# A change to a kernel

A Trainium2 kernel in raw Bass. Each change is traced through the code before it is run; then its result is given, and at the end why.

## The inputs

From the reference program:

~~~python
D_MODEL = 1024
BATCH = 1
SEQ = 512
DEPTH = 1
DEC_BATCH = 8
DEC_SEQ = 4
PAST_LEN = 4096
PAGE_SIZE = 128
SSD_INNER = D_MODEL
SSD_HEADDIM = 64
SSD_HEADS = SSD_INNER // SSD_HEADDIM
SSD_GROUPS = 2
SSD_REP = SSD_HEADS // SSD_GROUPS
SSD_STATE = 128
SSD_CONV = 4
SSD_CONV_DIM = SSD_INNER + 2 * SSD_GROUPS * SSD_STATE
CHUNK = 128
M_HEADS = 4
M_INNER = D_MODEL
M_HEADDIM = M_INNER // M_HEADS
POOL_WINDOWS = (2, 4, 8, 16)
POOL_GROUPS = len(POOL_WINDOWS)
POOL_WIDTH = D_MODEL
POOL_GW = POOL_WIDTH // POOL_GROUPS
POOL_BUF = max(POOL_WINDOWS) - 1
N_BRANCH = 3
N_EGROUPS = 4
EXP_PER_GROUP = 4
N_EXPERTS = N_EGROUPS * EXP_PER_GROUP
TOP_K = 2
D_FF_E = D_MODEL // 4
ALPHA = (2 * DEPTH) ** 0.25
BETA = (8 * DEPTH) ** -0.25
LN_EPS = 1e-5
RMS_EPS = 1e-6
_IN_SIZES = (SSD_INNER, SSD_CONV_DIM, SSD_HEADS,
             M_INNER, M_INNER, M_INNER, M_HEADS, M_HEADS, M_INNER,
             POOL_WIDTH,
             N_BRANCH * D_MODEL)
IN_DIM = sum(_IN_SIZES)
~~~

The reference program's inputs, by name, type and shape:

~~~text
x_prompt: float32 [1, 512, 1024]
x_sample: float32 [8, 4, 1024]
state_ssd: float32 [1, 8, 16, 64, 128]
state_conv: float32 [1, 8, 3, 1536]
state_mlstm_C: float32 [1, 8, 4, 256, 256]
state_mlstm_n: float32 [1, 8, 4, 256]
state_mlstm_m: float32 [1, 8, 4]
state_pool: float32 [1, 8, 15, 1024]
c_prompt: float32 [1, 1024]
c_sample: float32 [8, 1024]
w_ada_mix: float32 [1, 1024, 3072]
b_ada_mix: float32 [1, 3072]
w_in: float32 [1, 1024, 10776]
conv_w: float32 [1, 4, 1536]
conv_b: float32 [1, 1536]
ssd_A_log: float32 [1, 16]
ssd_dt_bias: float32 [1, 16]
ssd_D: float32 [1, 16]
ssd_norm_w: float32 [1, 1024]
mlstm_gate_b: float32 [1, 8]
mlstm_norm_w: float32 [1, 1024]
pool_w: float32 [1, 4, 256, 256]
pool_scale: float32 [1, 1024]
gate_b: float32 [1, 3072]
w_br_ssd: float32 [1, 1024, 1024]
w_br_mlstm: float32 [1, 1024, 1024]
w_br_pool: float32 [1, 1024, 1024]
w_out: float32 [1, 1024, 1024]
ln1_g: float32 [1, 1024]
ln1_b: float32 [1, 1024]
w_ada_ffn: float32 [1, 1024, 3072]
b_ada_ffn: float32 [1, 3072]
w_rt_group: float32 [1, 1024, 4]
b_rt_group: float32 [1, 4]
w_rt_expert: float32 [1, 1024, 16]
b_rt_expert: float32 [1, 16]
w_e_gate: float32 [1, 16, 1024, 256]
w_e_up: float32 [1, 16, 1024, 256]
w_e_down: float32 [1, 16, 256, 1024]
ln2_g: float32 [1, 1024]
ln2_b: float32 [1, 1024]
~~~

## The kernel

This version passes the check below. Parts that the changes do not touch are left out, as marked.

~~~python
from contextlib import ExitStack
import concourse.bass as bass
from concourse import mybir
F32 = mybir.dt.float32
U32 = mybir.dt.uint32
ALU = mybir.AluOpType
ACT = mybir.ActivationFunctionType
AX = mybir.AxisListType
P = 128
D = 1024
KT = D // P
TP, NSEQ, TS = 512, 8, 4
# ... lines 13 to 40 left out
def counts():
    at, groups, accs, g, a = {}, [], {}, 0, 0
    for b, (name, i) in enumerate(ORDER):
        at[name, i] = b
# ... lines 45 to 48 left out
    return at, groups + [g], accs
# ... lines 50 to 52 left out
NE = 16
XB = (2 * NT - 1) // P
NB = NE + XB
NBUF = 3
CST = {}
_at = 0
for _n, _w in (("ident", P), ("one", P), ("mean", P), ("mask", P), ("mask16", P), ("smask", 32), ("smask16", 32),
# ... lines 60 to 71 left out
def program(nc, wstream, xT, cT, cst, vec, wgate, segm, wrt, wexp, ssd0, conv0, caug0, m0, pool0, pool_raw,
            yT, ssd_p, conv_p, cm_p, mm_p, pool_p, ssd_s, conv_s, cm_s, mm_s, pool_s, pool_old,
            slots, u2rows, yrows):
    with ExitStack() as ctx:
        def sb(name, shape):
            return ctx.enter_context(nc.sbuf_tensor(name, shape, F32))
        def sem(name):
            return ctx.enter_context(nc.semaphore(name))
# ... lines 80 to 98 left out
        work = sb("work", [P, 8256])
        PS = ctx.enter_context(nc.psum_tensor("PS", [P, 8, 512], F32))
        def cc(name, rows=P):
            a, w = CST[name]
            return C[0:rows, a:a + w]
        def vv(name, i, n=1):
            a, _ = VEC[name]
            return V[:, a + i:a + i + n]
        ident, one, mean = cc("ident"), cc("one"), cc("mean")
        seqcol = cc("seqcol").rearrange("p (j t) -> p j t", j=NSEQ)
        wg = gs[:, 0, :].rearrange("p (k m) -> p k m", k=KT)
        seg0 = gs[:, 1, :]
        def carve(sizes):
            out, at = [], 0
            for n in sizes:
                out.append(work[:, at:at + n])
                at += n
            return out
        xdt, xw, Es, cbm, Bt, ytok, sT, CTm = carve([1024, 1024, 2048, 256, 256, 1024, 1024, 512])
        xs4 = sb("xs4", [P, 10, 4, 32])
        xs = xs4[:, :, 0, :]
        xsC = sb("xsC", [P, 2, 32])
        Btm = Es[:, 1024:1536].rearrange("p (q n) -> p q n", q=2)
        def s0t(g, j):
            tile, at = (0, j * 512) if g == 0 else (8, j * 512) if j < 4 else (28, (j - 4) * 512)
            return proj[:, tile:min(tile + 8, 32), :].rearrange("p a t -> p (a t)")[:, at:at + 512]
        def s0h(g, q):
            tile, at = ((0, 2048 * q), (8 + 20 * q, 0))[g]
            return proj[:, tile:min(tile + 8, 32), :].rearrange("p a t -> p (a t)")[:, at:at + 2048]
        no_rows = proj[:, 28:30, :].rearrange("p a t -> p (a t)")[:, 0:D]
        SQ = [G[:, i, :] for i in (0, 1, 4, 6)]
        cpad = merged[:].rearrange("p a t -> p (a t)")
        hist = cpad[:, 0:288].rearrange("p (i j k) -> p i j k", i=12, j=NSEQ)
        sx = cpad[:, 512:512 + 12 * 56].rearrange("p (i j k) -> p i j k", i=12, j=NSEQ)
        cin = cpad[:, 1536:1536 + 2 * NT].rearrange("p (b t) -> p b t", b=2)
        tail = cpad[:, 2720:2720 + 12 * 35].rearrange("p (i t) -> p i t", i=12)
        padP = [cpad[:, i * 1054:(i + 1) * 1054].rearrange("p (a t) -> p a t", a=2) for i in range(2)]
        padS = [cpad[:, 2108 + i * 304:2108 + (i + 1) * 304].rearrange("p (a j t) -> p a j t", a=2, j=NSEQ) for i in range(2)]
        phist = cpad[:, 3392:4352].rearrange("p (i j t) -> p i j t", i=8, j=NSEQ)
        upt = proj[:, 20:28, :]
        vaug_, kw, Em, qs, CT_, kwm_, caug_ = carve([1028, 1024, 512, 1024, 2056, 512, 2056])
        vaug = vaug_.rearrange("p (h v) -> p h v", h=4)
        CT = CT_.rearrange("p (h k v) -> p h k v", h=4, k=2)
        caug = caug_.rearrange("p (b j v) -> p b j v", b=2, j=4)
        CB = [caug[:, 0], caug[:, 1]] + [proj[:, a:a + 4, :].rearrange("p a t -> p (a t)")[:, i * 1028:(i + 1) * 1028]
                                         .rearrange("p (j v) -> p j v", j=4) for a in (8, 28) for i in range(2)]
        NCB = len(CB)
        sflat = xs4[:].rearrange("p a r t -> p (a r t)")
        hbuf, hstat = sflat[:, 0:1024], sflat[:, 1024:1088]
        scores = [kwm_[:, 0:256], kwm_[:, 256:512]]
        krep = kw.rearrange("p (i r t) -> p i r t", i=8, r=4)
        vrep = qs.rearrange("p (i r t) -> p i r t", i=8, r=4)
        vs, kws, qm_ = vaug_[:, 0:257], vaug_[:, 257:513], vaug_[:, 513:1025]
        qm = qm_.rearrange("p (k j t) -> p k j t", k=2, j=NSEQ)
        km = Em.rearrange("p (q d) -> p q d", q=2)
        nb, qss, Ems = kwm_[:, 0:257], kwm_[:, 257:321], kwm_[:, 321:353]
        pf = proj[:].rearrange("p a t -> p (a t)")
        rg = ring[:].rearrange("p r f -> p (r f)")
        E3 = [rg[:, 0:6144], pf[:, 0:6144], pf[:, 6144:12288]]
        Y3 = [pf[:, 12288 + i * 1024:12288 + (i + 1) * 1024] for i in range(3)]
# ... lines 159 to 165 stand in the diff
        zeros = ridx[:, 0:NB]
        n_further = ridx[0:1, 48 + XB:49 + XB]
        def row16(h, m=P):
            return ident[0:16, h:h + 1].to_broadcast([16, m])
        def row4(h, m=P):
            return ident[64:68, 64 + h:65 + h].to_broadcast([4, m])
        def acc(p):
            return PS[:, 2 * p:2 * p + 2, 0:HALF]
        def banks(b, n):
            return PS[:, b:b + n, :].rearrange("p b f -> p (b f)")
        def halves(t):
            return t.rearrange("p (h t) -> p h t", h=2)
        w_loaded = [sem(f"w_loaded{i}") for i in range(RING)]
        group_done = sem("group_done")
        acc_free = [sem("acc_free0"), sem("acc_free1")]
        small_loaded, x_loaded, rows_in_loaded = sem("small_loaded"), sem("x_loaded"), sem("rows_in_loaded")
        dve_step, act_step = sem("dve_step"), sem("act_step")
        ada_rows, ada_psum = sem("ada_rows"), sem("ada_psum")
        ada_ready, u_ready, gates_psum, xrow_ready, rabs_ready = (
            sem("ada_ready"), sem("u_ready"), sem("gates_psum"), sem("xrow_ready"), sem("rabs_ready"))
        rexp_ready, rw_ready, rln_ready, cumd_ready, rowexp_ready, rows_ready = (
            sem("rexp_ready"), sem("rw_ready"), sem("rln_ready"), sem("cumd_ready"), sem("rowexp_ready"),
            sem("rows_ready"))
        tok_psum, tok_ready, m_ready = sem("tok_psum"), sem("tok_ready"), sem("m_ready")
        conv_x, conv_tail, conv_in_loaded, conv_pre, conv_silu, z_silu = (
            sem(n) for n in ("conv_x", "conv_tail", "conv_in_loaded", "conv_pre", "conv_silu", "z_silu"))
        ssd_xb, ssd_bc, ssd_bt, ssd_seg, ssd_exp, ssd_w, ssd_yp, ssd_ytok, ssd_st, ssd_stdone, ssd_yTp, ssd_out = (
            sem(n) for n in ("ssd_xb", "ssd_bc", "ssd_bt", "ssd_seg", "ssd_exp", "ssd_w", "ssd_yp", "ssd_ytok",
                             "ssd_st", "ssd_stdone", "ssd_yTp", "ssd_out"))
        ssd_masks, s0_loaded, ssd_upd, ssd_updone = sem("ssd_masks"), sem("s0_loaded"), sem("ssd_upd"), sem("ssd_updone")
        sq_ready, ssq_psum, sd_ready, br_ready, gate_ready, gate_used = (
            sem("sq_ready"), sem("ssq_psum"), sem("sd_ready"), sem("br_ready"), sem("gate_ready"), sem("gate_used"))
        evac_qk, og_ready = sem("evac_qk"), sem("og_ready")
        ml_kv, ml_sc, ml_va, ml_d, ml_exp, ml_w, ml_qs, ml_num, ml_h, ml_sd, ml_hn, ml_hT, ml_out = (
            sem(n) for n in ("ml_kv", "ml_sc", "ml_va", "ml_d", "ml_exp", "ml_w", "ml_qs", "ml_num", "ml_h",
                             "ml_sd", "ml_hn", "ml_hT", "ml_out"))
        ml_st, ml_stdone, ml_upd, ml_updone, ml_rows, ml_rep, ml_inter, ml_nb = (
            sem(n) for n in ("ml_st", "ml_stdone", "ml_upd", "ml_updone", "ml_rows", "ml_rep", "ml_inter", "ml_nb"))
        caug_moved = [sem(f"caug_moved{i}") for i in range(NCB)]
        up_copied, phist_loaded, pool_step, pool_d, evac_pool, xr_loaded, r_ready = (
            sem(n) for n in ("up_copied", "phist_loaded", "pool_step", "pool_d", "evac_pool", "xr_loaded", "r_ready"))
        xs_ready, rep_psum = sem("xs_ready"), sem("rep_psum")
        ln_mu, ln_cen, ln_sq, ln_var, ln_sd, ln_norm, ln_done = (
            sem(n) for n in ("ln_mu", "ln_cen", "ln_sq", "ln_var", "ln_sd", "ln_norm", "ln_done"))
        u2_ready, rt_psum, rt_d, rt_e, rt_dd, rt_e2 = (
            sem(n) for n in ("u2_ready", "rt_psum", "rt_d", "rt_e", "rt_dd", "rt_e2"))
        ohs_ready, cnt_psum, cnt_used, pos_ready, list_zeroed, list_written, list_loaded, u2p, u2r_ready, u2_stored = (
            sem(n) for n in ("ohs_ready", "cnt_psum", "cnt_used", "pos_ready", "list_zeroed", "list_written", "list_loaded", "u2p",
                             "u2r_ready", "u2_stored"))
# ... lines 215 to 222 stand in the diff
            sem(n) for n in ("moe_ready", "moeT_psum", "moeT_ready", "zero_ready", "r2_ready"))
        rows_zeroed, cT_loaded = sem("rows_zeroed"), sem("cT_loaded")
        y_out, out_tile, rtT_psum, rtT_ready = sem("y_out"), sem("out_tile"), sem("rtT_psum"), sem("rtT_ready")
        stored = sem("stored")
        block = ctx.enter_context(nc.Block())
        @block.sync
        def _(sp):
            sp.dma_start(cTs[:], cT).then_inc(cT_loaded, 16)
            for i in range(RING):
                sp.dma_start(ring[:, i, :], wstream[i]).then_inc(w_loaded[i], 16)
                if i == 0:
                    sp.dma_start(C[:], cst).then_inc(small_loaded, 16)
                    sp.dma_start(V[:], vec).then_inc(small_loaded, 16)
            for b in range(RING, NBLOCKS):
                sp.wait_ge(group_done, GROUPS[b - RING + 1])
                sp.dma_start(ring[:, b % RING, :], wstream[b]).then_inc(w_loaded[b % RING], 16)
            sp.wait_ge(group_done, GROUPS[NBLOCKS])
            def expert_block(b, it=None):
                i = b % NBUF
                if b < NE:
                    src = wexp[b] if it is None else wexp[bass.ds(it * NBUF + b, 1)].rearrange("o p c -> (o p) c")
                else:
                    e = sp.value_load(ridx[0:1, 48 + b - NE:49 + b - NE], min_val=0, max_val=NE - 1)
                    src = wexp[bass.ds(e, 1)].rearrange("o p c -> (o p) c")
                sp.dma_start(E3[i], src).then_inc(e_loaded[i], 16)
            def result_block(b, it=None):
                v = b + 1
                sp.wait_ge(y_ready, v if it is None else it * NBUF + v)
                dst = yrows.rearrange("(p b) d -> p b d", b=NB)
                dst = dst[:, b, :] if it is None else dst[:, bass.ds(it * NBUF + b, 1), :].rearrange("p o d -> p (o d)")
                sp.dma_start(dst, Y3[b % NBUF]).then_inc(y_stored[b % NBUF], 16)
            expert_block(0)
            sp.wait_ge(ln_done, KT)
            for b in range(1, NBUF):
                expert_block(b)
            turns = (NE - NBUF) // NBUF
            with sp.Fori(0, turns) as it:
                for b in range(NBUF, 2 * NBUF):
                    sp.wait_ge(y_psum, it * NBUF + (b - NBUF + 1))
                    expert_block(b, it)
                    result_block(b - NBUF, it)
            for b in range((turns + 1) * NBUF, NE):
                sp.wait_ge(y_psum, b - NBUF + 1)
                expert_block(b)
                result_block(b - NBUF)
            for b in range(NE - NBUF, NE):
                result_block(b)
            sp.wait_ge(pos_ready, 1)
            further = sp.value_load(n_further, min_val=0, max_val=XB)
            with sp.If(further > 0):
                for b in range(NE, NB):
                    if b >= NE + NBUF:
                        sp.wait_ge(y_psum, b - NBUF + 1)
                    expert_block(b)
                    if b >= NE + NBUF:
                        result_block(b - NBUF)
                for b in range(NB - NBUF, NB):
                    result_block(b)
            for i in range(0, KT, 2):
                sp.wait_ge(ln_done, KT + i + 2)
# ... lines 283 to 285 left out
        def _(pool):
# ... lines 287 to 399 left out
            def rows_block(b):
                if b >= NBUF:
                    pool.wait_ge(xt_psum, b - NBUF + 1)
# ... lines 403 to 421 left out
        def _(pe):
            mm = nc.tensor.matmul
# ... lines 424 to 427 left out
            def dense_part(name, i, rhs, mi, first, last_):
                b, a = AT[name, i], ACCS[name, i]
                if first == 0:
                    wait_block(b)
                    pe.wait_ge(acc_free[mi], a // 2 + 1)
                for kt in range(first, last_):
                    for h in range(2):
                        last = mm(acc(mi)[:, h, :], wblk(b % RING, kt, mi), rhs[:, kt, h * HALF:(h + 1) * HALF],
# ... lines 436 to 449 left out
            def ada_block(n):
# ... lines 451 to 454 left out
                for r in range(2):
                    for j in range(4):
                        kt = 2 * j + r
                        last = mm(PS[32 * j:32 * j + 32, 4 + n % 2, 0:256], cTs[:, kt, :],
# ... lines 459 to 461 left out
            def ada_fold(n):
                pe.wait_ge(ada_rows, n + 1)
                pe.wait_ge(small_loaded, 32)
                for m in range(2):
                    last = mm(PS[:, 7, (2 * n + m) * 9:(2 * n + m + 1) * 9], arow[:, n % 2, m * P:(m + 1) * P], cc("fold")[:, 0:9],
# ... lines 467 to 476 left out
            for h in range(2):
                for kt in range(KT):
                    last = mm(PS[0:68, 4 + h, 0:HALF], wg[:, kt, :], uT[:, kt, h * HALF:(h + 1) * HALF],
# ... lines 480 to 486 left out
            for c, (t0, L) in enumerate(CHUNKS):
                for i, (g, r0, n) in enumerate(((6, 0, 16), (2, 0, 16), (3, 0, 16), (4, 0, 16),
                                                (1, 64, 4), (5, 64, 4), (0, 64, 4), (6, 64, 4))):
                    bank, col = (6, c * 64 + 16 * i) if i < 4 else (7, c * 16 + 4 * (i - 4))
                    nc.tensor.transpose(PS[0:L, bank, col:col + n], G[r0:r0 + n, g, t0:t0 + L],
                                        ident[r0:r0 + n, r0:r0 + n])
            mm(PS[:, 6, 320:512], one[0:16, :], G[0:16, 1, 0:192], start=True, stop=True)
            mm(PS[:, 7, 80:128], one[64:68, :], G[64:68, 2, 0:48], start=True, stop=True).then_inc(tok_psum, 1)
            for i in range(4, 6):
                if i == 5:
                    pe.wait_ge(tok_ready, 3)
                    mm(PS[:, 6, 0:80], cc("rep", 32), tg[0:32, 4, :], start=True, stop=True).then_inc(rep_psum, 1)
# ... lines 499 to 504 left out
            def ssd_in(s):
# ... lines 506 to 510 left out
                for i in range(4):
                    nc.tensor.transpose(PS[:, 4, i * P:(i + 1) * P], proj[:, 4 * g + i, cols], ident)
                nc.tensor.transpose(PS[:, 5, 0:P], proj[:, 8 + g, cols], ident)
                mm(PS[:, 5, 256:256 + P], proj[:, 8 + g, cols], proj[:, 10 + g, cols],
                   start=True, stop=True).then_inc(ssd_xb, 1)
            def ssd_rows(s):
# ... lines 517 to 520 left out
                for h in range(8):
                    last = mm(banks(6, 2)[:, h * P:(h + 1) * P], row16(8 * g + h), G[0:16, 2, cols],
                              start=True, stop=True)
                last.then_inc(ssd_bc, 1)
            def ssd_mid(s):
# ... lines 526 to 528 left out
                for h in range(8 * g, 8 * g + 8):
                    last = mm(PS[:, 4, (h - 8 * g) * 64:(h - 8 * g + 1) * 64], Es[:, h * P:(h + 1) * P],
                              xdt[:, h * 64:(h + 1) * 64], start=True, stop=True)
                if c:
                    last = mm(PS[:, 7, :], proj[:, 10 + g, cols], sT[:, g * 512:(g + 1) * 512],
# ... lines 534 to 536 left out
                mm(PS[:, 5, :], Bt[:, g * P:(g + 1) * P], xw[:, g * 512:(g + 1) * 512],
                   start=True, stop=True).then_inc(ssd_st, 1)
            def ssd_back(s):
                _, g = STEPS[s]
                pe.wait_ge(ssd_ytok, s + 1)
                for i in range(4):
                    last = nc.tensor.transpose(PS[:, 6, i * P:(i + 1) * P],
                                               ytok[:, (4 * g + i) * P:(4 * g + i + 1) * P], ident)
                last.then_inc(ssd_yTp, 1)
            def pool_linear(n0, n1):
# ... lines 547 to 549 left out
                for n in range(n0, n1):
# ... lines 551 to 553 left out
                    for k in range(2):
                        for h in range(2):
                            last = mm(acc(n % 2)[:, h, :], ring[:, b0 % RING, (g * 2 + k) * 256 + m * P:(g * 2 + k) * 256 + m * P + P],
# ... lines 557 to 587 left out
            for i in range(8):
                nc.tensor.transpose(banks(4, 2)[:, i * P:(i + 1) * P], four(i), ident)
            pe.wait_ge(ssd_out, NS)
            for g in range(2):
                nc.tensor.transpose(PS[:, 6, g * P:(g + 1) * P], four(8 + g), ident)
            for g in range(2):
                last = mm(PS[0:L, 6, 256 + g * L:256 + (g + 1) * L], xs[:, 8 + g, :], xsC[:, g, :],
                          start=True, stop=True)
            last.then_inc(ssd_xb, 1)
            for h in range(16):
                last = mm(PS[0:L, 7, h * L:(h + 1) * L], row16(h, L), G[0:16, 2, cols], start=True, stop=True)
# ... lines 599 to 601 left out
            for h in range(16):
                mm(banks(4, 2)[0:L, h * 64:(h + 1) * 64], Es[0:L, h * L:(h + 1) * L], xdt[0:L, h * 64:(h + 1) * 64],
# ... lines 604 to 607 left out
            for g in range(2):
                for q in range(2):
                    for r in range(4):
                        j = 4 * q + r
                        last = mm(PS[32 * r:32 * r + 32, 6 + g, :], CTm[:, (g * NSEQ + j) * 32:(g * NSEQ + j) * 32 + 32],
# ... lines 613 to 616 left out
            for i in range(8):
                last = mm(PS[:, 4, i * L:(i + 1) * L], ytok[:, i * P:(i + 1) * P], cc("fold"), start=True, stop=True)
# ... lines 619 to 621 left out
            def sample_update(n):
# ... lines 623 to 625 left out
                for r in range(4):
                    last = mm(PS[:, 4 + r, :], Btm[32 * r:32 * r + 32, q, g * P:(g + 1) * P],
# ... lines 628 to 638 left out
            for kt in range(KT):
                pe.wait_ge(sq_ready, kt + 1)
                for h in range(2):
                    last = mm(PS[:, 4 + h, 0:HALF], mean, SQ[kt % 4][:, h * HALF:(h + 1) * HALF], start=kt == 0, stop=kt == KT - 1)
# ... lines 643 to 662 left out
            def ml_front(s):
# ... lines 664 to 668 left out
                for i in range(4):
                    nc.tensor.transpose(PS[:, 4, i * P:(i + 1) * P], proj[:, qkv_tile(8 + 4 * g + i), cols], ident)
                for i in range(4):
                    last = nc.tensor.transpose(PS[:, 5, i * P:(i + 1) * P], proj[:, qkv_tile(16 + 4 * g + i), cols], ident)
                last.then_inc(ml_kv, 1)
                for r in range(2):
                    for j in range(2):
                        last = mm(PS[:, 7, (2 * r + j) * P:(2 * r + j + 1) * P], row4(2 * g + j),
                                  G[64:68, 3 + 2 * r, cols], start=True, stop=True)
                last.then_inc(ml_rows, 1)
            def ml_scores(s):
# ... lines 680 to 683 left out
                for j in range(2):
                    for k in range(2):
                        t = 2 * (2 * g + j) + k
                        last = mm(PS[:, 6, j * P:(j + 1) * P], proj[:, qkv_tile(8 + t), cols], proj[:, t, cols],
                                  start=k == 0, stop=k == 1)
                last.then_inc(ml_sc, 1)
            def ml_mid(s):
# ... lines 691 to 694 left out
                for j in range(2):
                    h = 2 * g + j
                    last = mm(PS[:, 4 + j, 0:257], Em[:, h * P:(h + 1) * P], vaug[:, h, :], start=True, stop=c == 0)
                    if c:
                        for k in range(2):
                            last = mm(PS[:, 4 + j, 0:257], qs[:, (2 * h + k) * P:(2 * h + k + 1) * P], CT[:, h, k, :],
                                      start=False, stop=k == 1)
                last.then_inc(ml_num, 1)
            def ml_states(s, j):
                h = 2 * STEPS[s][1] + j
                for k in range(2):
                    if j:
                        pe.wait_ge(ml_upd, 4 * s + k + 1)
                    mm(PS[:, 6 + k, 0:257], kw[:, h * 256 + k * P:h * 256 + (k + 1) * P], vaug[:, h, :],
                       start=True, stop=True).then_inc(ml_st, 1)
            def ml_back(s):
# ... lines 711 to 713 left out
                for i in range(4):
                    last = nc.tensor.transpose(PS[:, 6, i * P:(i + 1) * P],
                                               hbuf[:, (4 * g + i) * P:(4 * g + i + 1) * P], ident)
# ... lines 717 to 732 left out
            def sample_head(h):
# ... lines 734 to 737 left out
                for k in range(2):
                    nc.tensor.transpose(PS[:, 4, k * P:(k + 1) * P], krep[:, 2 * h + k].rearrange("p r t -> p (r t)"), ident)
                for k in range(2):
                    last = nc.tensor.transpose(PS[:, 6, k * P:(k + 1) * P], vrep[:, 2 * h + k].rearrange("p r t -> p (r t)"), ident)
                last.then_inc(ml_kv, 1)
                mm(PS[0:L, 5, L:2 * L], row4(h, L), G[64:68, 3, cols], start=True, stop=True)
                mm(PS[:, 5, 2 * L:3 * L], row4(h), G[64:68, 5, cols], start=True, stop=True)
                for k in range(2):
                    last = mm(PS[0:L, 5, 0:L], krep[:, 2 * h + k, 0, :], proj[:, 2 * h + k, cols], start=k == 0, stop=k == 1)
# ... lines 747 to 751 left out
                mm(PS[0:L, 4, 0:257], Ems[0:L, :], vs[0:L, :], start=True, stop=False)
                for q in range(4):
                    i, k, jh = 4 * h + q, q // 2, q % 2
                    pe.wait_ge(caug_moved[i % NCB], 32 * (i // NCB) + 16)
                    for r in range(4):
                        last = mm(PS[32 * r:32 * r + 32, 4, 0:257], qm[:, k, 4 * jh + r, :], CB[i % NCB][:, r, :],
# ... lines 758 to 760 left out
                    for r in range(4):
# ... lines 762 to 764 left out
                        mm(PS[:, 5 + m % 3, 0:257], km[32 * r:32 * r + 32, jh, k * P:(k + 1) * P], vs[32 * r:32 * r + 32, :],
# ... lines 766 to 769 left out
                mm(PS[0:L, 4, 0:257], cc("fold"), nb, start=True, stop=True).then_inc(ml_num, 1)
                fill(HEAD_FILL[2])
                pe.wait_ge(ml_hn, NS + h + 1)
                for k in range(2):
                    last = nc.tensor.transpose(PS[:, 4, k * L:(k + 1) * L], hbuf[0:L, h * 256 + k * P:h * 256 + (k + 1) * P],
                                               ident[0:L, 0:L])
# ... lines 776 to 779 left out
            fill(16 * len(FILL) - filled[0])
            pe.wait_ge(ml_out, NS + 4)
            for i in range(4):
                dense_block("br1", i, proj[:, 0:8, :])
            pe.wait_ge(gate_used, 24)
            def mean_tile(n, kt, src):
                pe.wait_ge(r_ready, KT * n + kt + 1)
                for h in range(2):
                    last = mm(PS[:, 4 + h, 0:HALF], mean, src[:, kt, h * HALF:(h + 1) * HALF], start=kt == 0, stop=kt == KT - 1)
                if kt == KT - 1:
                    last.then_inc(ln_mu, 1)
            def variance(n, sq):
                for kt in range(KT):
                    pe.wait_ge(ln_sq, KT * n + kt + 1)
                    for h in range(2):
                        last = mm(PS[:, 6 + h, 0:HALF], mean, sq[:, kt, h * HALF:(h + 1) * HALF], start=kt == 0, stop=kt == KT - 1)
                last.then_inc(ln_var, 1)
            for i in range(4):
                dense_block("out", i, merged)
                if i:
                    mean_tile(0, 2 * i - 2, proj)
                    mean_tile(0, 2 * i - 1, proj)
            mean_tile(0, 6, proj)
            mean_tile(0, 7, proj)
            variance(0, proj[:, 16:24, :])
            for kt in range(KT):
                pe.wait_ge(u2_ready, kt + 1)
                for h in range(2):
                    last = mm(PS[0:20, 4 + h, 0:HALF], wr[:, kt, :], uT[:, kt, h * HALF:(h + 1) * HALF],
                              start=kt == 0, stop=kt == KT - 1)
            last.then_inc(rtT_psum, 1)
            pe.wait_ge(rtT_ready, 1)
            for c, (t0, L) in enumerate(CHUNKS):
                last = nc.tensor.transpose(PS[0:L, 4, c * 20:(c + 1) * 20], gs[0:20, 0, t0:t0 + L], ident[0:20, 0:20])
            last.then_inc(rt_psum, 1)
            for c, (t0, L) in enumerate(CHUNKS):
                b = 2 * (c % 2)
                if c >= 2:
                    pe.wait_ge(u2r_ready, c - 1)
                for kt in range(KT):
                    last = nc.tensor.transpose(banks(b, 2)[0:L, kt * P:(kt + 1) * P], uT[:, kt, t0:t0 + L], ident)
                last.then_inc(u2p, 1)
            pe.wait_ge(ohs_ready, 1)
            for c, (t0, L) in enumerate(CHUNKS):
                for k in range(c + 1):
                    mm(PS[0:L, 4, c * NE:(c + 1) * NE], (one if k < c else cc("mask"))[:, 0:L], rt[:, k, 96:112],
                       start=k == 0, stop=k == c)
            for k in range(5):
                last = mm(PS[:, 4, 80:96], one, rt[:, k, 96:112], start=k == 0, stop=k == 4)
            last.then_inc(cnt_psum, 1)
            def at(b, it):
                return b if it is None else it * NBUF + b
            def rows_T(b, it=None):
                pe.wait_ge(x_got[b % NBUF], 16 * (b // NBUF + 1) if it is None else it * 16 + 16 * (b // NBUF + 1))
                if b:
                    pe.wait_ge(xt_ready, at(b, it))
                for kt in range(KT):
                    last = nc.tensor.transpose(banks(0, 2)[:, kt * P:(kt + 1) * P], X3[b % NBUF][:, kt * P:(kt + 1) * P], ident)
                last.then_inc(xt_psum, 1)
            def gate_up(b, it=None):
                pe.wait_ge(e_loaded[b % NBUF], 16 * (b // NBUF + 1) if it is None else it * 16 + 16 * (b // NBUF + 1))
# ... lines 841 to 864 stand in the diff
            def step(b, it=None, first=False, last=False):
                if not last:
                    rows_T(b + 1, it)
# ... lines 868 to 882 stand in the diff
            pe.wait_ge(pos_ready, 1)
            further = pe.value_load(n_further, min_val=0, max_val=XB)
            run_blocks(0, NE)
            with pe.If(further > 0):
                run_blocks(NE, NB)
            for c, (t0, L) in enumerate(CHUNKS):
                b = 2 * (c % 2)
                pe.wait_ge(moe_ready, c + 1)
                if c >= 2:
                    pe.wait_ge(moeT_ready, c - 1)
                for kt in range(KT):
                    last = nc.tensor.transpose(banks(b, 2)[:, kt * P:kt * P + L], BK[c][0][0:L, kt * P:(kt + 1) * P],
                                               ident[0:L, 0:L])
                last.then_inc(moeT_psum, 1)
            for kt in range(KT):
                mean_tile(1, kt, merged)
            variance(1, proj[:, 20:28, :])
        @block.scalar
        def _(act):
            made = {}
            def do(ins, s=act_step, n=1):
                ins.then_inc(s, 1)
                made[s] = made.get(s, 0) + 1
                act.wait_ge(s, made[s])
            for s in acc_free:
                act.sem_inc(s, 1)
            def evac_half(name, n, dst):
                act.wait_ge(group_done, done(name, n // 2, n % 2))
                nc.scalar.copy(halves(proj[:, dst, :]), acc(n % 2)).then_inc(acc_free[n % 2], 1)
            def evacuated(name, i, s, n):
                for x in acc_free:
                    act.wait_ge(x, ACCS[name, i] // 2 + 2)
                act.sem_inc(s, n)
            def ada_copy(n):
                act.wait_ge(group_done, done("ada", n))
                if n >= 2:
                    act.wait_ge(ada_psum, n - 1)
                nc.scalar.copy(arow[:, n % 2, :], PS[:, 4 + n % 2, 0:256]).then_inc(ada_rows, 1)
            for n in range(N_ADA_FIRST):
                ada_copy(n)
            act.wait_ge(gates_psum, 1)
            act.wait_ge(small_loaded, 32)
            do(nc.scalar.activation(halves(G[0:68, 0, :]), PS[0:68, 4:6, 0:HALF], ACT.Identity,
                                    bias=vv("row_bias", 0)[0:68]), xrow_ready)
            do(nc.scalar.activation(exl[0:16, 0, 0:1], vv("a_log", 0)[0:16], ACT.Exp))
            act.wait_ge(rabs_ready, 1)
            do(nc.scalar.activation(G[0:68, 1, :], G[0:68, 1, :], ACT.Exp, scale=-1.0), rexp_ready)
            act.wait_ge(rw_ready, 1)
            do(nc.scalar.activation(G[0:68, 5, :], G[0:68, 2, :], ACT.Ln), rln_ready)
            def z_tiles(first, last):
                for i in range(first, last):
                    act.wait_ge(group_done, done("z", i // 2, i % 2))
                    nc.scalar.activation(halves(proj[:, 12 + i, :]), acc(i % 2), ACT.Silu).then_inc(z_silu, 1)
                    act.wait_ge(z_silu, i + 1)
                    act.sem_inc(acc_free[i % 2], 1)
            z_tiles(0, 4)
            def row_exponentials():
                act.wait_ge(cumd_ready, 1)
                do(nc.scalar.activation(G[0:16, 3, :], G[0:16, 2, :], ACT.Exp))
                do(nc.scalar.activation(G[0:16, 4, :], G[0:16, 4, :], ACT.Exp))
# ... lines 943 to 1128 left out
            def block_step(b, it=None):
                i = b % NBUF
                v = b + 1 if it is None else it * NBUF + (b + 1)
                act.wait_ge(xt_psum, v)
                nc.scalar.copy(XT3[i], banks(0, 2).rearrange("p (k s) -> p k s", k=KT)).then_inc(xt_ready, 1)
                act.wait_ge(gu_psum, v)
                nc.scalar.activation(H3[i], PS[:, 2, 0:256], ACT.Silu).then_inc(sg_ready, 1)
            def run_blocks(first, last):
                turns = (last - first) // NBUF
                with act.Fori(0, turns) as it:
                    for b in range(first, first + NBUF):
                        block_step(b, it)
                for b in range(first + turns * NBUF, last):
# ... lines 1142 to 1153 left out
        def _(dve):
# ... lines 1155 to 1227 left out
            for k, (n, s0, w) in enumerate(((4, 0, P), (NSEQ, 4, TS))):
                ex = segs(G[:, 3, :], r16)[k][:, :, w - 1:w].rearrange("p s o -> p o s")
                do(v.tensor_tensor(dg16[:, :, s0:s0 + n], bc(ex, [16, 16, n]),
                                   bc(ident[r16, 0:16].unsqueeze(2), [16, 16, n]), ALU.mult))
                wp = segs(G[:, 5, :], r4)[k][:, :, w - 1:w].rearrange("p s o -> p o s")
                do(v.tensor_tensor(dg4[:, :, s0:s0 + n], bc(wp, [4, 4, n]),
                                   bc(ident[r4, 64:68].unsqueeze(2), [4, 4, n]), ALU.mult))
# ... lines 1235 to 1570 left out
                do(v.tensor_tensor(dst, rank, bc(mn, [P, 5, 4]), ALU.is_equal))
            one_hot(R(0, 4), R(20, 21), R(24, 28), R(21, 22), R(28, 32))
            do(v.tensor_tensor(R(24, 28), R(0, 4), bc(R(20, 21), [P, 5, 4]), ALU.subtract), rt_d)
            dve.wait_ge(rt_e, 1)
            do(v.tensor_reduce(R(22, 23), R(24, 28), AX.X, ALU.add))
            do(v.reciprocal(R(22, 23), R(22, 23)))
            g4 = R(32, 48).rearrange("p c (g j) -> p c g j", g=4)
            do(v.tensor_tensor(g4, R(4, 20).rearrange("p c (g j) -> p c g j", g=4),
                               bc(R(28, 32).unsqueeze(3), [P, 5, 4, 4]), ALU.mult))
            do(v.tensor_reduce(R(48, 52), R(32, 48).rearrange("p c (g j) -> p c j g", g=4), AX.X, ALU.add))
            one_hot(R(48, 52), R(20, 21), R(24, 28), R(21, 22), R(52, 56))
            do(v.tensor_scalar(R(24, 28), R(52, 56), -BIG, None, ALU.mult))
            do(v.tensor_tensor(R(48, 52), R(48, 52), R(24, 28), ALU.add))
            one_hot(R(48, 52), R(23, 24), R(24, 28), R(21, 22), R(56, 60))
            do(v.tensor_tensor(R(60, 61), R(23, 24), R(20, 21), ALU.subtract), rt_dd)
            dve.wait_ge(rt_e2, 1)
            do(v.tensor_scalar(R(61, 62), R(60, 61), 1.0, None, ALU.add))
            do(v.reciprocal(R(61, 62), R(61, 62)))
            do(v.tensor_tensor(R(61, 62), R(61, 62), R(22, 23), ALU.mult))
            do(v.tensor_tensor(R(62, 63), R(61, 62), R(60, 61), ALU.mult))
            g44 = lambda a: R(a, a + 16).rearrange("p c (g j) -> p c g j", g=4)
            for a, o in ((64, 52), (80, 56)):
                do(v.tensor_tensor(g44(a), bc(R(28, 32).unsqueeze(3), [P, 5, 4, 4]), bc(R(o, o + 4).unsqueeze(2), [P, 5, 4, 4]),
                                   ALU.mult))
            do(v.tensor_tensor(R(96, 112), R(64, 80), R(80, 96), ALU.add))
            do(v.memset(rt[32:64, 4, 96:112], 0.0))
            do(v.memset(rt[64:P, 4, 96:112], 0.0), ohs_ready)
            tot, xtra, offs, dbase = (route[:, 16 * i:16 * i + 16] for i in range(4))
            dve.wait_ge(cnt_psum, 1)
            do(v.tensor_copy(tot, PS[:, 4, 80:96]))
            do(v.memset(rt[:, 4, 112:128], 0.0))
            do(v.tensor_copy(rt[:, 0:4, 112:128], PS[:, 4, 0:64].rearrange("p (c e) -> p c e", c=4)))
            do(v.tensor_copy(rt[0:32, 4, 112:128], PS[0:32, 4, 64:80]), cnt_used)
            do(v.tensor_scalar(xtra, tot, P + 0.5, None, ALU.is_gt))
            for j in (2, 3, 4):
                do(v.scalar_tensor_tensor(xtra, tot, j * P + 0.5, xtra, ALU.is_gt, ALU.add))
            do(v.tensor_tensor_scan(offs, one[:, 0:NE], xtra, 0.0, ALU.mult, ALU.add))
            do(v.scalar_tensor_tensor(dbase, offs, NE - 1.0, xtra, ALU.add, ALU.subtract))
            do(v.tensor_tensor(dbase, dbase, cc("eid"), ALU.subtract))
            cnt, tmp = R(112, 128), R(128, 144)
            J = R(144, 160)
            do(v.tensor_scalar(J, cnt, P + 0.5, None, ALU.is_gt))
            do(v.tensor_tensor(tmp, J, bc(dbase.unsqueeze(1), [P, 5, NE]), ALU.mult))
            for j in (2, 3, 4):
                do(v.scalar_tensor_tensor(J, cnt, j * P + 0.5, J, ALU.is_gt, ALU.add))
            do(v.scalar_tensor_tensor(tmp, J, 1.0 - NB * P, tmp, ALU.mult, ALU.add))
            do(v.scalar_tensor_tensor(tmp, cnt, float(NB), tmp, ALU.mult, ALU.add))
            do(v.tensor_tensor(tmp, tmp, bc(cc("eid").unsqueeze(1), [P, 5, NE]), ALU.add))
            for k, a in enumerate((64, 80)):
                do(v.tensor_tensor(cnt, R(a, a + 16), tmp, ALU.mult))
                do(v.tensor_reduce(route[:, 80 + 5 * k:85 + 5 * k].unsqueeze(2), cnt, AX.X, ALU.add))
            do(v.tensor_scalar(route[:, 80:90], route[:, 80:90], -float(NB), None, ALU.add))
            do(v.tensor_copy(ridx[:, 24:34], route[:, 80:90]))
            do(v.tensor_copy(ridx[:, 40:45], cc("tok")))
            xbt = G[:, 0, 0:XB * NE].rearrange("p (b e) -> p b e", b=XB)
            do(v.tensor_tensor(xbt, bc(offs.unsqueeze(1), [P, XB, NE]), bc(cc("xb").unsqueeze(2), [P, XB, NE]), ALU.is_le))
            do(v.tensor_reduce(route[:, 96:96 + XB].unsqueeze(2), xbt, AX.X, ALU.add))
            do(v.tensor_scalar(route[:, 96:96 + XB], route[:, 96:96 + XB], NE - 1.0, None, ALU.min))
            do(v.tensor_copy(ridx[:, 48:48 + XB], route[:, 96:96 + XB]))
            do(v.tensor_copy(n_further, offs[0:1, NE - 1:NE]), pos_ready)
            def hidden(b, it=None):
# ... lines 1632 to 1641 stand in the diff
                if b >= NBUF:
                    k = 16 * (b // NBUF)
                    dve.wait_ge(y_stored[i], k if it is None else it * 16 + k)
                v.tensor_copy(Y3[i], banks(4, 2)).then_inc(y_ready, 1)
            def step(b, it=None, first=False):
# ... lines 1647 to 1653 stand in the diff
                for b in range(first, first + peel):
                    step(b, first=b == first)
                with dve.Fori(0, turns) as it:
                    for b in range(first + peel, first + peel + NBUF):
                        step(b, it)
                for b in range(first + peel + turns * NBUF, last):
                    step(b)
                result(last - 1)
            further = dve.value_load(n_further, min_val=0, max_val=XB)
            run_blocks(0, NE)
            with dve.If(further > 0):
                run_blocks(NE, NB)
            for c, (t0, L) in enumerate(CHUNKS):
                dve.wait_ge(back_got[c], 32)
                a, b = BK[c][0][0:L, :], BK[c][1][0:L, :]
                do(v.tensor_scalar(a, a, rt[0:L, c, 61:62], None, ALU.mult))
                do(v.scalar_tensor_tensor(a, b, rt[0:L, c, 62:63], a, ALU.mult, ALU.add), moe_ready)
            dve.wait_ge(moeT_ready, 5)
            for i in range(KT):
                t = uT[:, i, :]
                do(v.tensor_scalar(t[:, 0:TP], t[:, 0:TP], adaF[:, 16 + i, 0:1], None, ALU.mult))
                do(v.tensor_tensor(seq(t), seq(t), per_seq(adaF, 16 + i), ALU.mult))
                do(v.scalar_tensor_tensor(merged[:, i, :], merged[:, i, :], ALPHA, t, ALU.mult, ALU.add), r_ready)
            layer_norm(1, merged[:])
INS = ("wstream", "xT", "cT", "cst", "vec", "wgate", "segm", "wrt", "wexp", "ssd0", "conv0", "caug0", "m0", "pool0", "pool_raw")
OUTS = (("yT", (P, KT, NT)), ("ssd_p", (P, 1024)), ("conv_p", (P, 12, 3)), ("cm_p", (P, 2056)), ("mm_p", (4, 1)),
        ("pool_p", (P, 8, 15)), ("ssd_s", (2, P, 4096)), ("conv_s", (P, 12, 32)), ("cm_s", (16, P, 4, 257)),
        ("mm_s", (4, 32)), ("pool_s", (P, 8, 32)),
        ("pool_old", (NSEQ, 11 * D)))
def constants(np):
    c = np.zeros((P, NCST), np.float32)
    def put(name, a):
        s, w = CST[name]
        a = np.asarray(a, np.float32)
        c[:a.shape[0], s:s + w] = a.reshape(a.shape[0], w)
    i = np.arange(P)
    put("ident", np.eye(P))
    put("one", np.ones((P, P)))
    put("mean", np.full((P, P), 1.0 / D))
    mask = (i[:, None] <= i[None, :]) * 1.0
    put("mask", mask)
    put("mask16", mask / 16)
    q = np.arange(32)
    sm = ((q[:, None] <= q[None, :]) & (q[:, None] // TS == q[None, :] // TS)) * 1.0
    put("smask", sm)
    put("smask16", sm / 16)
    own = (q[:, None] // TS == np.arange(NSEQ)[None, :]) * 1.0
    put("tokseq", own)
    put("seqcol", np.broadcast_to(own.T.reshape(1, -1), (P, NSEQ * 32)))
    put("rank", np.broadcast_to(np.arange(4) - 4.0, (P, 4)))
    inv = np.stack([1.0 / np.minimum(np.arange(16) + 1, 2 << g) for g in range(4)])
    put("invcnt", np.broadcast_to(inv.reshape(1, -1), (P, 64)))
    put("eid", np.broadcast_to(np.arange(NE), (P, NE)))
    put("xb", np.broadcast_to(np.arange(XB), (P, XB)))
    put("tok", np.arange(P)[:, None] + P * np.arange(5)[None, :])
    put("eps", np.broadcast_to(np.array([1e-5, 1e-6]), (P, 2)))
    put("fold", i[:, None] % 32 == np.arange(32)[None, :])
    put("rep", (i[0:32, None] == i[None, :] % 32) * 1.0)
    put("jmask", i[:, None] % 32 // TS == 4 * np.arange(2)[None, :] + i[:, None] // 32)
    seg = np.ones((P, NT), np.float32)
    seg[:, [0, 128, 256, 384] + [TP + TS * j for j in range(NSEQ)]] = 0.0
# ... lines 1715 to 1803 left out
~~~

## The check

Each version is built for the chip and then run in the instruction-level simulator with its race detector on. The run must end, and the outputs must be finite and agree with the reference within bounds. A version can fail by a data race, a semaphore race, a deadlock, NaN or inf, wrong values, a read of memory that it has not written, or a refusal by the build. The simulator fills memory that was never written with NaN and refuses most reads of bytes that still belong to an earlier tile. The race detector takes semaphore waits and drains, with what follows from them, as order. Queue order serves between TensorE's matmuls and transposes, except in the row-tile case below; on another engine it does not order a compute instruction's write after an earlier compute instruction's read, whatever the distance. It also counts as data races, when nothing orders them, two engines on one PSUM bank and 32-partition quadrant, reads included; two matmuls from different row tiles of one tiling mode into one bank and quadrant; and two Pool instructions in which different Q7 cores both read or both write the same 16 partitions, the cores being counted from each operand's start partition. A wait on an engine's compute instruction covers its earlier compute instructions. Most reads of SBUF or PSUM bytes last written under another tensor's name are refused, padding included.

## Change 1, to the kernel above

~~~diff
--- before.py
+++ after.py
@@ -159,7 +159,6 @@
         X3 = [work[:, i * 1024:(i + 1) * 1024] for i in range(3)]
         XT3 = [work[:, (3 + i) * 1024:(4 + i) * 1024].rearrange("p (k s) -> p k s", k=KT) for i in range(3)]
         H3 = [work[:, 6144 + i * 256:6400 + i * 256] for i in range(3)]
-        HT3 = [work[:, 6912 + i * 256:7168 + i * 256] for i in range(3)]
         arow = work[:, 4352:4352 + 512].rearrange("p (i c) -> p i c", i=2)
         u2r = [work[:, i * 1024:(i + 1) * 1024] for i in range(5)]
         BK = [[pf[:, (2 * c + k) * 1024:(2 * c + k + 1) * 1024] for k in range(2)] for c in range(5)]
@@ -215,8 +214,8 @@
         e_loaded = [sem(f"e_loaded{i}") for i in range(NBUF)]
         x_got = [sem(f"x_got{i}") for i in range(NBUF)]
         y_stored = [sem(f"y_stored{i}") for i in range(NBUF)]
-        xt_psum, xt_ready, gu_psum, sg_ready, h_ready, h_psum, hT_ready, y_psum, y_ready = (
-            sem(n) for n in ("xt_psum", "xt_ready", "gu_psum", "sg_ready", "h_ready", "h_psum", "hT_ready", "y_psum",
+        xt_psum, xt_ready, gu_psum, sg_ready, h_ready, y_psum, y_ready = (
+            sem(n) for n in ("xt_psum", "xt_ready", "gu_psum", "sg_ready", "h_ready", "y_psum",
                              "y_ready"))
         back_got = [sem(f"back_got{c}") for c in range(len(CHUNKS))]
         moe_ready, moeT_psum, moeT_ready, zero_ready, r2_ready = (
@@ -841,24 +840,18 @@
                 pe.wait_ge(xt_ready, at(b + 1, it))
                 if b:
                     pe.wait_ge(h_ready, at(b, it))
-                for kt in range(KT):
-                    last = mm(PS[:, 2, :], XT3[b % NBUF][:, kt, :], E3[b % NBUF][:, kt * 512:(kt + 1) * 512],
-                              start=kt == 0, stop=kt == KT - 1)
+                for m in range(4):
+                    for kt in range(KT):
+                        last = mm(PS[:, 2, m * P:(m + 1) * P], E3[b % NBUF][:, kt * 512 + m * P:kt * 512 + (m + 1) * P],
+                                  XT3[b % NBUF][:, kt, :], start=kt == 0, stop=kt == KT - 1)
                 last.then_inc(gu_psum, 1)
-            def hidden_T(b, it=None):
+            def down(b, it=None):
                 pe.wait_ge(h_ready, at(b + 1, it))
-                if b:
-                    pe.wait_ge(hT_ready, at(b, it))
-                for f in range(2):
-                    last = nc.tensor.transpose(PS[:, 3, f * P:(f + 1) * P], H3[b % NBUF][:, f * P:(f + 1) * P], ident)
-                last.then_inc(h_psum, 1)
-            def down(b, it=None):
-                pe.wait_ge(hT_ready, at(b + 1, it))
                 if b:
                     pe.wait_ge(y_ready, at(b, it))
                 for n in range(2):
                     for f in range(2):
-                        last = mm(PS[:, 4 + n, :], HT3[b % NBUF][:, f * P:(f + 1) * P],
+                        last = mm(PS[:, 4 + n, :], H3[b % NBUF][:, f * P:(f + 1) * P],
                                   E3[b % NBUF][:, 4096 + f * 1024 + n * 512:4096 + f * 1024 + (n + 1) * 512],
                                   start=f == 0, stop=f == 1)
                 last.then_inc(y_psum, 1)
@@ -868,15 +861,16 @@
                 gate_up(b, it)
                 if not first:
                     down(b - 1, it)
-                hidden_T(b, it)
             def run_blocks(first, last):
-                turns = (last - first - 2) // NBUF
+                peel = 1 + NBUF
+                turns = (last - first - 1 - peel) // NBUF
                 rows_T(first)
-                step(first, first=True)
+                for b in range(first, first + peel):
+                    step(b, first=b == first)
                 with pe.Fori(0, turns) as it:
-                    for b in range(first + 1, first + 1 + NBUF):
+                    for b in range(first + peel, first + peel + NBUF):
                         step(b, it)
-                for b in range(first + 1 + turns * NBUF, last):
+                for b in range(first + peel + turns * NBUF, last):
                     step(b, last=b == last - 1)
                 down(last - 1)
             pe.wait_ge(cnt_used, 1)
@@ -1632,10 +1626,6 @@
                 i, v_ = b % NBUF, (b + 1 if it is None else it * NBUF + (b + 1))
                 dve.wait_ge(sg_ready, v_)
                 v.tensor_tensor(H3[i], H3[i], PS[:, 2, 256:512], ALU.mult).then_inc(h_ready, 1)
-            def hidden_back(b, it=None):
-                i, v_ = b % NBUF, (b + 1 if it is None else it * NBUF + (b + 1))
-                dve.wait_ge(h_psum, v_)
-                v.tensor_copy(HT3[i], PS[:, 3, 0:256]).then_inc(hT_ready, 1)
             def result(b, it=None):
                 i, v_ = b % NBUF, (b + 1 if it is None else it * NBUF + (b + 1))
                 dve.wait_ge(y_psum, v_)
@@ -1647,7 +1637,6 @@
                 hidden(b, it)
                 if not first:
                     result(b - 1, it)
-                hidden_back(b, it)
             def run_blocks(first, last):
                 peel = 1 if first else 1 + NBUF
                 turns = (last - first - peel) // NBUF
~~~

### Trace

1. The hunks in order.
- Views: `HT3` (work columns 6912 to 7680) is removed.
- Semaphores: `h_psum` and `hT_ready` are removed from the names, the tuple and the generator; seven targets now take seven names.
- PE `gate_up`: eight 512-wide matmuls into bank 2 become 4 x 8 matmuls of 128 columns, with `E3` stationary and `XT3` moving. `hidden_T` (bank 3) goes. `down` waits on `h_ready` and takes `H3` as its stationary operand.
- PE `step` loses `hidden_T`; `run_blocks` peels four steps and changes `turns`.
- DVE: `hidden_back` and its call in `step` go.

2. Is the new product the right one? A matmul gives lhsT.T @ rhs. The stationary slice `E3[...][:, kt * 512 + m * P:...]` is [128 rows of D, 128 hidden columns], and `XT3[...][:, kt, :]` is [128 rows of D, 128 tokens]. The output is [hidden, token]. Tiles m = 0, 1 fill columns 0:256 and m = 2, 3 fill 256:512. The old product put weight columns 0:256 in bank columns 0:256, on which ACT ran `ACT.Silu`, so gate stays in the lower half and up in the upper. `hidden` multiplies `H3[i]` by `PS[:, 2, 256:512]`: position f*128+t on partition p pairs gate hidden f*128+p with up hidden f*128+p at token t.

3. `down` uses `H3[...][:, f * P:(f + 1) * P]` as [hidden in tile f, token] against the weight rows at `4096 + f * 1024 + n * 512`, whose partitions are the same hidden units. The output is [token, 512 columns]. This is what `HT3` held before, so the transpose is absorbed. Tokens stay in separate columns, so an unused row mixes with no other.

4. Accumulation in bank 2: four groups share a bank and all quadrants, each with `start=kt == 0`. Does m=1's start damage m=0? The Trainium skill's PSUM page says that a first matmul clears bits, not data, over the whole 2 KiB bank, and that only a group still open loses its sum. Here kt is the inner loop, so m=0 has finished all eight before m=1 starts. Every column is freshly overwritten. Each output is 128 fp32, inside one bank. This closes.

5. Bank 2 reuse. `gate_up(b)` waits `h_ready >= b`, so DVE has finished its read for block b-1. That DVE instruction waited on `sg_ready >= b`, so ACT's read is covered too. ACT reads only after `gu_psum >= b+1`, which sits on the last of the 32 matmuls; the TensorE page states that matmuls complete in program order. No two engines meet in the bank.

6. H3 slots: the transposes that used to read `H3` are gone, and the reader is now the later `down`. Can ACT overwrite the slot too early? Block 3 uses slot 0, last read by `down(0)`. PE order is step 1: rows_T(2), gate_up(1), down(0); step 2: rows_T(3), gate_up(2), down(1); step 3: rows_T(4), gate_up(3), down(2). ACT writes slot 0 for block 3 after `gu_psum >= 4`, from gate_up(3), which follows down(0). In a middle trip, block 10 needs `gu_psum >= 11`, while down(7) was issued in step 8, before gate_up(10). In the extra blocks, block 19 comes after down(16) in step 17 and gate_up(19) in step 19. The slot closes.

7. H3 read after write: `down(b)` waits `h_ready >= b+1`, the increment on the DVE multiply itself. The multiply in turn waited for `sg_ready >= b+1`, the ACT write. ACT's next write into that slot is after PE, so DVE's and ACT's earlier writes are ordered as well.

8. Banks 4 and 5. The removed `hT_ready` wait also implied that an earlier `result` had been done; does anything now stand for it? `down(b)` has `if b: pe.wait_ge(y_ready, at(b, it))`. In a loop starting at b=1, `down(0, it)` would skip this wait for blocks 3, 6 and 9. With the new peel the loop bodies are b = 4, 5, 6, hence down(3..5, it), and `if b` is true. At it=0 the waits are `y_ready >= 3, 4, 5`; at it=2 they are 9, 10, 11 for blocks 9, 10, 11. For block 16 the wait is 16, met by the first run's `result(15)`. Only down(0) has no wait. PE passes `cnt_used` and `pos_ready` before the run, which follow the bank 4 routing reads on DVE. What last read bank 5 before is in left-out code; down(0) also stands behind `h_ready >= 1` from DVE, later in DVE's order than those steps. This closes.

9. Trip counts. First run: peel = 4, `turns = (16 - 0 - 1 - 4) // 3` = 3. Steps 0..3 are peeled, 4..12 are looped, and `range(13, 16)` gives 13, 14 and 15, with last=True at 15. Second run: XB = 1087 // 128 = 8, NB = 24, turns = 3 // 3 = 1. Steps 16..19 are peeled, 20..22 are looped and 23 is last. All blocks occur once, and rows_T stops at 15 and at 23.

10. Register waits in the loop. `rows_T(b + 1, it)` with b+1 = 5, 6, 7 waits `it * 16 + 32`, `+ 48`, `+ 48`; block 7+3*2 = 13 has 13 // 3 + 1 = 5, so 80 = 32 + 48. `gate_up(4, it)` at it=1 is block 7: 16 + 32 = 48 = 16 * (7 // 3 + 1). Slots are kept, because a turn advances by NBUF.

11. Deadlock? DVE step(b) is `hidden(b)` then `result(b-1)`. hidden(b) needs gate_up(b), which PE issues before down(b-1) and which needs only `h_ready >= b`, xt_ready, and the load. result(b-1) needs down(b-1), which needs `h_ready >= b` (already met) and `y_ready >= b-1` from the previous DVE step. At the end down(15) needs `h_ready >= 16` and `y_ready >= 15`, both given in DVE step 15; `result(15)` follows. DVE counts: 4 peeled plus 4 turns of 3 covers 0..15; second run 1 + 2*3 + 1 covers 16..23. No cycle.

12. Other slots. XT3: block b's copy follows `xt_psum >= b+1` from rows_T(b) in step b-1, after gate_up(b-2), so the reader b-3 is finished. E3: SP reloads after `y_psum` of block b, and down(b) follows gate_up(b). Y3: `result` keeps its `y_stored` waits. X3's reader and `xt_psum` are untouched. Each semaphore is still raised by one producer, in order; `e_loaded` keeps one transfer per slot in flight.

13. Operands: stationary 128 x 128 and moving 128 x 128 fp32 in SBUF, output in PSUM, all from partition 0. DVE's multiply still takes one PSUM tensor. Bank 3 is only left unused between the earlier transposes and the final ones, which stand behind `moe_ready`. Whether left-out lines name `HT3` or `hT_ready` cannot be seen.

14. The riskiest new access is `down` reading H3 three slots deep. It closes by `act.wait_ge(gu_psum, v)`, with gate_up(b) issued behind down(b-2). The second is the missing `y_ready` wait in looped blocks, closed by `peel = 1 + NBUF`. No fault was reached, so the forecast is that the outputs agree and the version passes.

Verdict before the run: it passes the check (chance of passing: 92 in 100).

### Result

The version passed the check. It also gave the right result on a Trainium2 chip.

## Why change 1 passed

A near version failed with a data race:

~~~text
PsumBankConflict: PSUM bank conflict (core 0): PE WRITE(PS) and the earlier DVE READ(PS) both use PSUM bank 4, partitions 0-31, and nothing orders them: the earlier instruction is DVE instruction #897 and engine PE is only synchronized with DVE instructions through #896.
Prior Instruction I-8472 : DVE TensorCopy wait:S[y_psum]>=3 out=[dt.float32@proj_set+14336:[[17408, 128], [1, 1024]]] in=[dt.float32@PS_set+2048:[[4096, 128], [1, 1024]]]  update:S[y_ready]++1
[cut]
~~~

From that version to this one:

~~~diff
--- before.py
+++ after.py
@@ -863,11 +863,13 @@
                     down(b - 1, it)
             def run_blocks(first, last):
-                turns = (last - first - 2) // NBUF
+                peel = 1 + NBUF
+                turns = (last - first - 1 - peel) // NBUF
                 rows_T(first)
-                step(first, first=True)
+                for b in range(first, first + peel):
+                    step(b, first=b == first)
                 with pe.Fori(0, turns) as it:
-                    for b in range(first + 1, first + 1 + NBUF):
+                    for b in range(first + peel, first + peel + NBUF):
                         step(b, it)
-                for b in range(first + 1 + turns * NBUF, last):
+                for b in range(first + peel + turns * NBUF, last):
                     step(b, last=b == last - 1)
                 down(last - 1)
~~~

The place that could most easily break is PSUM banks 4 and 5, which `down` writes and DVE's `result` reads. Before change 1, `down(b)` waited for `hT_ready`, raised by `hidden_back(b)`, which DVE ran after `result(b-1)`; that also ordered the read. Its replacement, `h_ready`, is raised by `hidden(b)`, which DVE runs before `result(b-1)`. Only `if b: pe.wait_ge(y_ready, at(b, it))` is left, and `if b` tests the Python number, not the block at run time.

In the near version the loop began at `first + 1`, so its body held `down(0, it)` with no `y_ready` wait. At it = 1 that is block 3, behind only `h_ready >= 4`. The message agrees: the DVE read waits for `S[y_psum]>=3` and writes at +14336 = 12288 + 2048, which is `Y3[2]`, so it is `result(2)`. PE is synchronized through #896, likely `hidden(3)`, and the read is #897, next in DVE's order.

`peel = 1 + NBUF` starts the loop at `down(3, it)`, whose wait is `it * 3 + 3`. The rule that two engines on one bank and quadrant need an order comes from the check, the message and the PSUM page.

The trace in hindsight. Step 8 decided it: it asked what replaced the order that `hT_ready` had implied, named blocks 3, 6 and 9 as the ones a loop from b = 1 would leave without a wait, and found 3, 4, 5 and 9, 10, 11 for the new body. The message shows that hazard at block 3; blocks 6 and 9 are not run. Recounted, the 3 and 1 PE turns and the 4 and 2 DVE turns hold. Step 8 left the earlier readers of bank 5 to left-out code and step 13 left possible unseen uses of `HT3`; the build and the simulator pass settle these for the checker, and the chip run gave the right result.

To carry over. When a removed stage takes a semaphore wait with it, list what else that wait ordered. In a hardware loop, check any `if b:` around a remaining wait at the body's Python value, since later turns inherit the first turn's choice.
